# Two-layer hybrid block: gated recurrence, pooling, causal latent attention, normalised output

A Trainium2 kernel in Tile, and a series of changes to it. Each change is traced through the code, then its result is given.

The kernel runs two layers over 2048 positions in chunks of 512; each layer feeds a gated recurrence, a pooling branch and six-head causal attention into an output projection with a residual, and a last normalisation follows. Most matrix operands are split into high and low fp16, bf16 or fp32r parts, and several matmuls per product accumulate in one PSUM bank. For attention, `row_max` finds each query's maximum over permitted keys and stores its negative, scaled, in row 96 of the query tile; `scores` forms key-by-query scores, exponentiates them on ScalarE and multiplies by values into `acc`, and `finish` normalises, transposes and gates the result. Side work is written as Python generators that `spawn` and `tick` interleave, which fixes the code order of the instructions. Semaphores are derived from tile accesses, and tiles of one tag share a fixed number of slots, granted in code order at first write.

## The inputs

The reference program's inputs, by name, type and shape:

~~~text
x: float32 [1, 2048, 1024]
norm_g: float32 [2, 1024]
w_in: float32 [2, 1024, 2336]
conv_w: float32 [2, 4, 384]
conv_b: float32 [2, 384]
w_rg: float32 [2, 6, 64, 64]
b_rg: float32 [2, 384]
w_ig: float32 [2, 6, 64, 64]
b_ig: float32 [2, 384]
lru_lambda: float32 [2, 384]
q_norm_g: float32 [2, 384]
w_uq: float32 [2, 384, 576]
kv_norm_g: float32 [2, 256]
w_ukv: float32 [2, 256, 768]
w_pool: float32 [2, 4, 64, 64]
pool_scale: float32 [2, 256]
w_out: float32 [2, 1024, 1024]
final_norm_g: float32 [1024]
~~~

## The kernel

This version passes the check below. Parts that the changes do not touch are left out, as marked.

~~~python
import numpy as np
import concourse.bacc as bacc
import concourse.bass as bass
import concourse.tile as tile
from concourse import mybir
from concourse.bass_utils import run_bass_kernel_spmd
F32 = mybir.dt.float32
F32R = mybir.dt.float32r
F16 = mybir.dt.float16
BF16 = mybir.dt.bfloat16
I32 = mybir.dt.int32
AF = mybir.ActivationFunctionType
ALU = mybir.AluOpType
AX = mybir.AxisListType
PSUM = bass.MemoryType.PSUM
DRAM = bass.MemoryType.DRAM
L = 2
D = 1024
S = 2048
C = 512
NC = S // C
KD = D // 128
EPS = 1e-6
LN64 = float(np.log(64.0))
QK_SCALE = float(96.0 ** -0.5)
NZW = 6
LASTC = ((0, 256), (256, 512))
RATES = (6, 5, 5)
WARM = 34
PT = 4
YG = 4
NL = 17
HL = 1
QE = 2
MP = (2, 2, 2, 2)
UL = 3
FINE = 2
BANKS = {"mm": 3, "ax": 2, "sm": 1, "po": 1, "su": 1}
PAR = {}
NPAR = 0
# ... lines 41 to 43 left out
RUNITS = [((p, c), (p, c + 1)) for p in range(3) for c in range(0, NC, 2)]
MAGIC = float(0x5F3759DF)
VH = 129
VW = 6 * VH
QB = 129
def body(nc, tc, a, ctx):
    pool = lambda name, side, **kw: tc.tile_pool(name=name, bufs=1, side=side, reuse_waits="tile", **kw)
    cst = ctx.enter_context(pool("cst", "left"))
    big = ctx.enter_context(pool("big", "left"))
    zwp = ctx.enter_context(pool("zwp", "left"))
    tp = ctx.enter_context(pool("tp", "left"))
    psum = ctx.enter_context(tc.tile_pool(name="psum", bufs=1, space=PSUM))
    dram = ctx.enter_context(tc.tile_pool(name="dram", bufs=1, space=DRAM))
    zwt = [zwp.tile([128, 8 * VW], F16, name=f"zw{i}") for i in range(2)]
    def T(name, dt=F32):
        return tp.tile([128, 512], dt, tag="t", bufs=7, name=name)
    def PS(tag, name):
        return psum.tile([128, 512], F32, tag=tag, bufs=BANKS[tag], name=name)
    def dbg(key, shape):
        if key in a:
            return a[key]
        return dram.tile(shape, F32, name=key)
    idb = cst.tile([128, 128], BF16, name="idb")
    mkk = cst.tile([128, 128], BF16, name="mkk")
    mkq = cst.tile([128, 512], BF16, name="mkq")
    on22 = cst.tile([128, 128], F32R, name="on22")
    ones = on22[:].bitcast(F32)
    idt = cst.tile([128, 128], F32, name="idt")
    junk = cst.tile([128, 512], BF16, name="junk")
    tiny = cst.tile([128, 2], F32, name="tiny")
    gp = cst.tile([128, L, 3, 4], F32, name="gp")
    par = cst.tile([128, NPAR], F32, name="par")
    gs = cst.tile([128, L, KD], F32, name="gs")
    hsc = cst.tile([128, L, 2], F32, name="hsc")
    hinv = cst.tile([128, L], F32, name="hinv")
    gsq = cst.tile([128, L], F32, name="gsq")
    def view(name, *shape):
        o, n = PAR[name]
        v = par[:, o : o + n]
        if len(shape) == 2:
            return v.rearrange("p (a b) -> p a b", a=shape[0])
        if len(shape) == 3:
            return v.rearrange("p (a b c) -> p a b c", a=shape[0], b=shape[1])
        return v
    ng, prm, kg, qg = view("ng", L, KD), view("prm", L, 3, 8), view("kg", L, 2), view("qg", L, 3)
    pscl, fg, rcnt = view("pscl", L, 2), view("fg", KD), view("rcnt", 2, 17)
    one = T("one")
    nc.vector.memset(one[:, 0:128], 1.0)
    nc.vector.tensor_copy(on22[:], one[:, 0:128])
    nc.vector.memset(tiny[:, 0:1], 1e-30)
    nc.vector.memset(tiny[:, 1:2], LN64)
    nc.vector.memset(mkq[:], 0.0)
    def masks():
        idf = T("idf")
        nc.sync.dma_start(idf[:, 0:384], a["masks"])
        nc.vector.tensor_copy(idb[:], idf[:, 0:128])
        nc.vector.tensor_copy(idt[:], idf[:, 0:128])
        nc.vector.tensor_copy(mkq[:, 384:512], idf[:, 128:256])
        nc.vector.tensor_copy(mkk[:], idf[:, 256:384])
    def gate_params(room):
        o, n = PAR["prm"]
        nc.sync.dma_start(room[:, 0:n], a["par"][:, o : o + n])
        pr = room[:, 0:n].rearrange("p (a b c) -> p a b c", a=L, b=3)
        nc.vector.tensor_scalar(gp[:, :, :, 0:2], pr[:, :, :, 5:7], 0.5, None, ALU.mult)
        lam = pr[:, :, :, 7:8]
        sp = room[:, n : n + 15 * L].rearrange("p (a b c) -> p a b c", a=L, b=3)
        e_, y_, q_, w_, m_ = (sp[:, :, :, i : i + 1] for i in range(5))
        nc.scalar.activation(w_, lam, AF.Abs)
        nc.scalar.activation(e_, w_, AF.Exp, scale=-1.0)
        nc.vector.tensor_scalar(q_, e_, 2.0, None, ALU.add)
        nc.vector.reciprocal(q_, q_)
        nc.vector.tensor_tensor(y_, e_, q_, ALU.mult)
        nc.vector.tensor_tensor(q_, y_, y_, ALU.mult)
        nc.vector.tensor_scalar(w_, q_, 1.0 / 19.0, 1.0 / 17.0, ALU.mult, ALU.add)
        for d in (15.0, 13.0, 11.0, 9.0, 7.0, 5.0, 3.0, 1.0):
            nc.vector.tensor_tensor(w_, w_, q_, ALU.mult)
            nc.vector.tensor_scalar(w_, w_, 1.0 / d, None, ALU.add)
        nc.vector.tensor_tensor(w_, w_, y_, ALU.mult)
        nc.vector.tensor_scalar(m_, lam, -1.0, 0.0, ALU.mult, ALU.max)
        nc.vector.tensor_scalar(w_, w_, 2.0, None, ALU.mult)
        nc.vector.tensor_tensor(m_, m_, w_, ALU.add)
        nc.vector.tensor_scalar(gp[:, :, :, 2:3], m_, -4.0, None, ALU.mult)
        nc.vector.tensor_scalar(gp[:, :, :, 3:4], m_, 2.0, None, ALU.mult)
    side = []
    clock = [0]
    def step(item):
        try:
            item[0] = clock[0] + max(1, next(item[1]))
        except StopIteration:
            side.remove(item)
    def spawn(gen):
        item = [clock[0], gen]
        side.append(item)
        step(item)
    def tick():
        clock[0] += 1
        for item in list(side):
            if item[0] <= clock[0]:
                step(item)
    fine = []
    def between():
        if fine and next(fine[0], None) is None:
            fine.pop(0)
    def pow2(ss, out):
        hb = tp.tile([128, 2], I32, tag="p2h", bufs=4, name="hb")
        o = out.bitcast(I32)
        if ss.shape[1] > 1:
            nc.vector.tensor_reduce(out[:, 0:1], ss, AX.X, ALU.add)
            ss = out[:, 0:1]
        nc.vector.tensor_scalar(o[:, 0:1], ss.bitcast(I32), 24, None, ALU.logical_shift_right)
        nc.vector.tensor_scalar(hb[:, 0:1], o[:, 0:1], -1.0, 203.0, ALU.mult, ALU.add)
        nc.vector.tensor_scalar(hb[:, 1:2], o[:, 0:1], 51.0, None, ALU.add)
        nc.vector.tensor_scalar(o, hb[:], 23, None, ALU.logical_shift_left)
    def gains():
        ps = PS("sm", "pp")
        for l in range(L):
            nc.scalar.activation(junk[:, 0:KD], ng[:, l, :], AF.Square, accum_out=gsq[:, l : l + 1])
        nc.tensor.matmul(ps[:, 0:L], ones, gsq[:], start=True, stop=True)
        for l in range(L):
            pow2(ps[:, l : l + 1], hsc[:, l, :])
            nc.vector.tensor_scalar(gs[:, l, :], ng[:, l, :], hsc[:, l, 0:1], 2.0 ** -4, ALU.mult, ALU.mult)
            nc.vector.tensor_scalar(hinv[:, l : l + 1], hsc[:, l, 1:2], 2.0 ** 4, None, ALU.mult)
    def small(name, n=2, dt=F32, bufs=4):
        return cst.tile([128, n], dt, tag=name, bufs=bufs, name=name)
    def prep(srcs, gains, outs, sc, tag="sm", done=None):
        raws = []
        ssq = tp.tile([128, 8], F32, tag="ssq", bufs=4, name="ssq")
        for src in srcs:
            kp, n = src.shape[1], src.shape[2]
            raw = T("raw")
            r = raw[:, 0 : kp * n].rearrange("p (k n) -> p k n", k=kp)
            nc.sync.dma_start(r, src)
            raws.append((raw, r, kp, n))
        yield 1
        for i, (raw, r, kp, n) in enumerate(raws):
            if gains is not None:
                nc.gpsimd.tensor_tensor(r, r, gains[i].unsqueeze(2).broadcast_to([128, kp, n]), ALU.mult)
            nc.scalar.activation(
                junk[:, 0 : kp * n], raw[:, 0 : kp * n], AF.Square, accum_out=ssq[:, i : i + 1]
            )
        yield 1
        ps = PS(tag, "pp")
        n = len(raws)
        nc.tensor.matmul(ps[:, 0:n], ones, ssq[:, 0:n], start=True, stop=True)
        pow2(ps[:, 0:n], sc)
        for (raw, r, kp, n), (hi, lo) in zip(raws, outs):
            nc.scalar.activation(hi, r, AF.Copy, scale=sc[:, 0:1])
            nc.vector.scalar_tensor_tensor(lo, r, sc[:, 0:1], hi, ALU.mult, ALU.subtract)
        if done is not None:
            done()
    def halve(acc, hi, lo):
        nc.scalar.activation(hi, acc, AF.Copy)
        nc.vector.tensor_tensor(lo, acc, hi.bitcast(F32), ALU.subtract)
        return hi, lo
    def colsum(ps, parts):
        for n, x in enumerate(parts):
            nc.tensor.matmul(ps, on22[:], x, start=n == 0, stop=n == 1)
    def rsqrt_compact(psrc, n, post):
        tr = T("tr")
        w = psrc.shape[1]
        nc.vector.transpose(tr[:, 0:w], psrc)
        v = tp.tile([128, w // 32], F32, tag="rv", bufs=3, name="rv")
        y = tp.tile([128, w // 32], F32, tag="ry", bufs=8, name="ry")
        t = tp.tile([128, w // 32], F32, tag="rt", bufs=3, name="rt")
# ... lines 208 to 221 left out
    def spread(y, rb):
        nc.vector.transpose(
            rb.rearrange("p (b j) -> p b j", j=32), y[:].unsqueeze(2).broadcast_to([128, y.shape[1], 32])
        )
    ydr = [dbg(f"y{l}", [KD, 128, S]) for l in range(L)]
    sgd = [dbg(f"sg{l}", [3, 128, S]) for l in range(L)]
    krd = [dram.tile([NC, 32, 2, C], F16, name=f"kr{l}") for l in range(L)]
    wodr = [dram.tile([KD, 128, 2, KD, 128], F16, name=f"wo{l}") for l in range(L)]
    xdr = [dbg(f"x{l}", [KD, 128, S]) for l in range(L)]
    PASSES = ((0, 0), (0, 1), (1, 0))
    CS = [slice(c * C, (c + 1) * C) for c in range(NC)]
    swap = [(i + 16) % 32 for i in range(32)]
    def layer_start(l, rinv):
        zt = pool("zt", "right")
        st = {"l": l, "zw": {}, "zt": zt, "zp": zt.__enter__(), "x": a["xT"] if l == 0 else xdr[l - 1]}
        hab = [big.tile([128, 2, KD, S // 2], F16, tag=t, name="h" + t) for t in "AB"]
        st["h"] = lambda i, k, c: hab[c // 2][:, i, k, C * (c % 2) : C * (c % 2) + C]
        def LT(name, dt=F32):
            return st["zp"].tile([128, 528], dt, tag="l", bufs=NL, name=name)
# ... lines 241 to 283 left out
    ZSETS = ((0, 3, 15, 16, 17), (1, 4, 11, 13), (2, 5, 12, 14), (6, 7), (8, 9, 10))
    ZORDER = tuple(m for z in ZSETS for m in z)
# ... lines 286 to 291 left out
        def done():
            nc.vector.tensor_tensor(sc[:, 2:3], sc[:, 1:2], hinv[:, l : l + 1], ALU.mult)
            nc.vector.tensor_scalar(sc[:, 3:4], sc[:, 2:3], 0.5, None, ALU.mult)
# ... lines 295 to 318 left out
    def layer(st):
        l = st["l"]
        last = l + 1 == L
        LT = st["LT"]
# ... lines 323 to 326 left out
        lsa = mq.tile([128, 11, 528], F32, tag="cqh", name="lsa")
        lsb = mp.tile([128, 7, 528], F32, tag="ckh", name="lsb")
        ssy = cst.tile([128, NC, KD], F32, tag="ssy", bufs=2, name="ssy")
        def emit_y(y, k, c):
            nc.sync.dma_start(ydr[l][k, :, CS[c]], y)
            nc.scalar.activation(junk[:], y, AF.Square, accum_out=ssy[:, c, k : k + 1])
# ... lines 333 to 346 left out
        def lru_weights():
            for j in range(3):
                gr = T("gr")
                g3 = gr[:, 0:256].rearrange("p (g m) -> p g m", g=2)
                nc.sync.dma_start(g3, a["wg"][l, j])
                gw = mq.tile([128, 2, 2, 128], F32R, tag="wq", bufs=3, name="gw")
                nc.scalar.activation(gw[:, 0], g3, AF.Copy)
                nc.vector.tensor_tensor(gw[:, 1], g3, gw[:, 0].bitcast(F32), ALU.subtract)
                gws.append(gw)
        def parted(x):
            xs = LT("xa", F32R)[:, 0:C], LT("xb", F32R)[:, 0:C]
            for t, h, o in ((xs[0], slice(0, 64), slice(64, 128)), (xs[1], slice(64, 128), slice(0, 64))):
                nc.scalar.activation(t[h], x[h], AF.Copy)
                nc.vector.tensor_tensor(t[o], x[h], t[h].bitcast(F32), ALU.subtract)
            return xs
        halo = cst.tile([128, 3, 4], F32, tag="halo", bufs=1, name="halo")
        nc.vector.memset(halo[:], 0.0)
        def scratch(c, n):
            x = 6 * (c % 2) + n
            return lsa[:, x, 0:C] if x < 11 else lsb[:, x - 11, 0:C]
# ... lines 367 to 394 left out
        def lru_out(j, c, ps, sc):
            sg = scratch(c, 5)
            nc.scalar.activation(sg, ps[:], AF.Tanh, scale=sc[:, 3:4])
            nc.vector.scalar_tensor_tensor(sg, sg, 1.0, ps[:], ALU.add, ALU.mult)
            yield YG + 1
            tr, ti, tt, hsn = (scratch(c, n) for n in (1, 2, 3, 4))
            nc.vector.scalar_tensor_tensor(ti, tr, 0.5, ti, ALU.mult, ALU.mult)
            nc.vector.tensor_tensor_scan(hsn, tt, ti, halo[:, j, 3:4], ALU.mult, ALU.add)
            nc.vector.tensor_copy(halo[:, j, 3:4], hsn[:, C - 1 : C])
            nc.vector.scalar_tensor_tensor(sg, sg, sc[:, 3:4], hsn, ALU.mult, ALU.mult)
            emit_y(sg, j, c)
        pws = {}
        H = 15
        def pool_weights(j):
            gr = T("gr")
            nc.sync.dma_start(gr[:, 0:128], a["wp"][l, j])
            pw = LT("pw", F32R)[:, 0:256].rearrange("p (i m) -> p i m", i=2)
            nc.scalar.activation(pw[:, 0], gr[:, 0:128], AF.Copy)
            nc.vector.tensor_tensor(pw[:, 1], gr[:, 0:128], pw[:, 0].bitcast(F32), ALU.subtract)
            prev = tp.tile([128, 16], F32, tag="phalo", bufs=2, name="prev")
            nc.vector.memset(prev[:], 0.0)
            pws[j] = (pw, prev)
# ... lines 417 to 449 left out
        def pool_gate(j, c, ps, sc):
            sg = LT("sg")[:, 0:C]
            nc.scalar.activation(sg, ps[:], AF.Tanh, scale=sc[:, 3:4])
            nc.vector.scalar_tensor_tensor(sg, sg, 1.0, ps[:], ALU.add, ALU.mult)
            yf = small("yf", 1, bufs=4)
            nc.vector.tensor_tensor(yf[:], sc[:, 3:4], pscl[:, l, j : j + 1], ALU.mult)
            pg_[j, c] = (sg, yf, None)
            return
            yield
        hats = {}
        lat = {}
        def latent(kind, i, c, ps, sc):
            n = 2 if kind == "k" else 3
            if kind not in hats:
                nm = "ckh" if kind == "k" else "cqh"
                hats[kind] = (mp if kind == "k" else mq).tile([128, 2, n, S], F16, tag=nm, name=nm)
# ... lines 466 to 492 left out
        wr = mp.tile([128, 2, KD, 32], F16, tag="wr", name="wr")
        krt = mp.tile([128, 2, 512], F16, tag="krt", name="krt")
        def krope():
# ... lines 496 to 515 left out
            nc.gpsimd.tensor_tensor(kr, kr, ct, ALU.mult)
            nc.gpsimd.tensor_tensor(ksw, ksw, sn, ALU.mult)
            nc.vector.tensor_tensor(kr, kr, ksw, ALU.add)
            nc.scalar.activation(krt[:, 0, :], kr, AF.Copy)
            nc.vector.tensor_tensor(krt[:, 1, :], kr, krt[:, 0, :], ALU.subtract)
            nc.sync.dma_start(krd[l].rearrange("c r i x -> (c r) i x"), krt[:])
        wk = mp.tile([128, 2, 2, 384], F16, name="wk")
        wv = mp.tile([128, 2, 2, 384], F16, name="wv")
# ... lines 524 to 544 left out
        def value_weights():
            yield from prep(
                [a["wukv"][l, :, i : i + 1, 384:768] for i in range(2)],
                [kg[:, l, i : i + 1] for i in range(2)],
                [(wv[:, 0, i : i + 1, :], wv[:, 1, i : i + 1, :]) for i in range(2)],
                vsc[:],
            )
            nc.vector.tensor_scalar(gbf[:], gbf[:], 4.0, vsc[:, 1:2], ALU.mult, ALU.mult)
        def query_weights():
            ks = (slice(0, 2), slice(2, 3))
            for _ in range(3):
                wq.append(mq.tile([128, 2, 3, 192], F16, tag="wq", bufs=3, name="wq"))
            yield from prep(
                [a["wuq"][l, p, :, k, :] for p in range(3) for k in ks],
                [qg[:, l, k] for p in range(3) for k in ks],
                [(wq[p][:, 0, k, :], wq[p][:, 1, k, :]) for p in range(3) for k in ks],
                qsc[:],
            )
# ... lines 563 to 565 left out
        def attn_gate(j, c, ps, sc):
            sg = LT("sg")[:, 0:C]
            nc.scalar.activation(sg, ps[:], AF.Tanh, scale=sc[:, 3:4])
            nc.vector.scalar_tensor_tensor(sg, sg, 1.0, ps[:], ALU.add, ALU.mult)
            nc.sync.dma_start(sgd[l][j, :, CS[c]], sg)
            if c == 0:
                nc.vector.tensor_copy(gbf[:, j : j + 1], sc[:, 3:4])
            return
            yield
        kq = []
        def head_tiles(p, where, tag):
            t = where.tile([128, 2, 4, S], F16, tag=tag, name=f"kq{p}")
            kq.append(t)
            nc.gpsimd.memset(t[96:97, :, 0, :], 32768.0)
            for h in range(2):
                for i in range(2):
                    nc.sync.dma_start(
                        t[64:96, h, i, :].rearrange("r (c x) -> r c x", c=NC), krd[l][:, :, i, :].rearrange("c r x -> r c x")
                    )
        def split64(p, i, c, ps, scale):
            t = tp.tile([128, 2, 512], F16, tag="t", bufs=7, name="pq")
            nc.scalar.activation(t[:, 0, :], ps[:], AF.Copy, scale=scale)
            nc.vector.scalar_tensor_tensor(t[:, 1, :], ps[:], scale, t[:, 0, :], ALU.mult, ALU.subtract)
            for h in range(2):
                nc.sync.dma_start(kq[p][0:64, h, i : i + 2, CS[c]], t[64 * h : 64 * h + 64, :, :])
        def keys(p, c, tag):
            ps = PS(tag, "kps")
            for n in range(6):
                k, (i, j) = n // 3, PASSES[n % 3]
                nc.tensor.matmul(
                    ps[:], wk[:, i, k, 128 * p : 128 * p + 128], hats["k"][:, j, k, CS[c]], start=n == 0, stop=n == 5
                )
            split64(p, 0, c, ps, sig[:, 2:3])
        vt = [t[:].rearrange("p (t h x) -> p t h x", t=8, h=6) for t in zwt]
        def values_of(t, tag):
            ps = PS(tag, "vps")
            for n in range(6):
                k, (i, j) = n // 3, PASSES[n % 3]
                nc.tensor.matmul(
                    ps[:, 0:384], hats["k"][:, j, k, 128 * t : 128 * t + 128], wv[:, i, k, :],
                    start=n == 0, stop=n == 5,
# ... lines 607 to 609 left out
            if t % 8 == 0:
                nc.gpsimd.memset(vt[t // 8][:, :, :, 128:129], 1.0)
            nc.scalar.activation(v[:, :, 64:128], p3, AF.Copy, scale=2.0 ** -11)
            nc.vector.scalar_tensor_tensor(
                v[:, :, 0:64], p3, 2.0 ** -11, v[:, :, 64:128], ALU.mult, ALU.subtract
            )
        def query(p, c, tag):
            ps = PS(tag, "qps")
            for n in range(9):
                k, (i, j) = n // 3, PASSES[n % 3]
                nc.tensor.matmul(
                    ps[:], wq[p][:, i, k, 0:128], hats["q"][:, j, k, CS[c]], start=n == 0, stop=n == 8
                )
            split64(p, 2, c, ps, 2.0 ** -13)
        def q_rope(x, tag):
            units = RUNITS[x]
            ps = PS(tag, "qrp")
            ct, sn, qs = T("ct"), T("sn"), T("qsw")
            nc.sync.dma_start(ct[:], a["rq"][x, 0])
            nc.sync.dma_start(sn[:], a["rq"][x, 1])
            for n in range(9):
                k, (i, j) = n // 3, PASSES[n % 3]
                for u, (p, c) in enumerate(units):
                    nc.tensor.matmul(
                        ps[64 * u : 64 * u + 64, :],
                        wq[p][:, i, k, 128:192],
                        hats["q"][:, j, k, CS[c]],
                        start=n == 0,
                        stop=n == 8,
                        tile_position=(0, 64 * u),
                    )
            nc.vector.stream_shuffle(qs[:], ps[:], mask=swap)
            nc.vector.scalar_tensor_tensor(ct[:], ps[:], 2.0 ** -13, ct[:], ALU.mult, ALU.mult)
            nc.vector.scalar_tensor_tensor(sn[:], qs[:], 2.0 ** -13, sn[:], ALU.mult, ALU.mult)
            nc.vector.tensor_tensor(ct[:], ct[:], sn[:], ALU.add)
            t = tp.tile([128, 2, 512], F16, tag="t", bufs=7, name="pr")
            nc.scalar.activation(t[:, 0, :], ct[:], AF.Copy)
            nc.vector.tensor_tensor(t[:, 1, :], ct[:], t[:, 0, :], ALU.subtract)
            for g, (p, c, h) in enumerate([(p, c, h) for p, c in units for h in range(2)]):
                nc.sync.dma_start(kq[p][64:96, h, 2:4, CS[c]], t[32 * g : 32 * g + 32, :, :])
        def row_max(qc, p, per):
            t = kq[p]
            mx = tp.tile([128, 8, 4], F32, tag="mx", bufs=2, name="mx")
            segs = [(h, j, s) for h in range(2) for j in range(4) for s in range(qc + 1)]
            for x, (h, j, s) in enumerate(segs):
                q0 = qc * C + 128 * j
                n = C if s < qc else 128 * (j + 1)
                pm = PS("ax", "pm")
                nc.tensor.matmul(
                    pm[:, 0:n], t[0:96, h, 2, q0 : q0 + 128], t[0:96, h, 0, s * C : s * C + n], start=True, stop=True
                )
                m = mx[:, 4 * h + j, s : s + 1]
                if s < qc:
                    nc.vector.tensor_reduce(m, pm[:], AX.X, ALU.max)
                else:
                    nc.vector.tensor_tensor_reduce(
                        out=pm[:, 0:n], in0=pm[:, 0:n], in1=mkq[:, C - n : C], op0=ALU.add, op1=ALU.max,
                        scale=1.0, scalar=-3.0e38, accum_out=m,
                    )
                if x % per == per - 1 and x < len(segs) - 1:
                    yield 1
            nm = tp.tile([128, 8], F16, tag="nm", bufs=2, name="nm")
            if qc:
                m8 = tp.tile([128, 8], F32, tag="m8", bufs=2, name="m8")
                nc.vector.tensor_reduce(m8[:], mx[:, :, 0 : qc + 1], AX.X, ALU.max)
                src = m8[:]
            else:
                src = mx[:, :, 0]
            nc.vector.tensor_scalar(nm[:], src, -(2.0 ** -15), None, ALU.mult)
            yield 1
            for h in range(2):
                pr = PS("ax", "pr")
                for j in range(4):
                    nc.tensor.matmul(
                        pr[96:97, 128 * j : 128 * j + 128], nm[:, 4 * h + j : 4 * h + j + 1], idb[:],
                        start=True, stop=True, tile_position=(0, 96),
                    )
                nc.scalar.activation(t[96:97, h, 2, CS[qc]], pr[96:97, :], AF.Copy)
        units = [(qc, p) for qc in range(NC) for p in range(3)]
        maxed = set()
        def maxima(us, per):
            for u in us:
                while (u[1], u[0] // 2) not in have:
                    yield 1
                if u not in maxed:
                    yield from row_max(*u, per[u[0]])
                    maxed.add(u)
        def early():
            for t in range(6):
                values_of(t, "ax")
                yield 1
            head_tiles(0, big, "A")
            for c in range(NC):
                keys(0, c, "ax")
                yield 1
            for c in range(2):
                while lat.get(("q", c)) != "done":
                    yield 1
                query(0, c, "ax")
                yield 1
            q_rope(0, "ax")
            yield 1
            for qc in range(2):
                yield from row_max(qc, 0, 3)
                maxed.add((qc, 0))
        wosc = []
        def out_prep():
            ks = (slice(0, 4), slice(4, 8))
            for n in range(KD):
                sc = small("wosc", 2, bufs=8)
                parts = [tp.tile([128, 2, 4, 128], F16, tag="t", bufs=7, name="wp") for _ in ks]
                yield from prep(
                    [a["wout"][l, n, :, k, :] for k in ks], None, [(w[:, 0], w[:, 1]) for w in parts], sc[:]
                )
                for k, w in zip(ks, parts):
                    nc.sync.dma_start(wodr[l][n][:, :, k, :], w[:])
                wosc.append(sc)
                yield 3
# ... lines 728 to 737 left out
        }
        for g, (m, c) in enumerate(groups):
            if g < g1 and (g == 0 or (g + HL) % len(ZSETS[0]) == 0):
                nxt = (g + HL) // len(ZSETS[0]) + (1 if l == 0 else 2)
                if nxt < NC:
                    early_room = [lsb[:, 3 + n, 0:C] for n in range(4)] + [lsa[:, (7 + n) % 11, 0:C] for n in range(10)]
                    spawn(st["hstage"](nxt, True, early_room if l == 0 and nxt == 1 else None))
            for ev in events.get(g, ()):
                ev()
# ... lines 747 to 775 left out
        def bank():
            turn[0] += 1
            return ("mm", "po", "mm", "su", "sm")[turn[0] % 5]
# ... lines 779 to 795 left out
        pp = ppo.__enter__()
        wo, ap_ = {}, []
        def out_weights():
            for n in range(KD):
                w = ap_[0].tile([128, 2, KD, 128], F16, tag="wo", bufs=8, name="wo")
                nc.sync.dma_start(w[:], wodr[l][n])
                wo[n] = (w, wosc[n])
                yield 2
        ready = {}
        def finish(qc, p, acc):
            o = T("o")
            o4 = o[:].rearrange("p (j h d) -> p j h d", j=4, h=2)
            sg = T("sg")
            nc.sync.dma_start(sg[:], sgd[l][p, :, CS[qc]])
            r = tp.tile([128, 4, 2], F32, tag="rv", bufs=3, name="r")
            for h, a_ in enumerate(acc):
                nc.vector.reciprocal(r[:, :, h], a_[:, 64 : 3 * QB + 65 : QB])
                b3 = a_[:, 65 : 3 * QB + 65].rearrange("p (j x) -> p j x", j=3)
                nc.scalar.copy(o4[:, 0, h, :], a_[:, 0:64])
                nc.scalar.copy(o4[:, 1:4, h, :], b3[:, :, 64:128])
                nc.vector.tensor_tensor(o4[:, 1:4, h, :], o4[:, 1:4, h, :], b3[:, :, 0:64], ALU.add)
            o8 = o[:].rearrange("p (b d) -> p b d", b=8)
            nc.vector.tensor_tensor(
                o8, o8, r[:].rearrange("p j h -> p (j h)").unsqueeze(2).broadcast_to([128, 8, 64]), ALU.mult
            )
            yield 1
            pt = PS("ax", "pt")
            for j in range(4):
                nc.tensor.transpose(pt[:, 128 * j : 128 * j + 128], o[:, 128 * j : 128 * j + 128], idt[:])
            y = T("y")
            nc.vector.scalar_tensor_tensor(y[:], pt[:], gbf[:, p : p + 1], sg[:], ALU.mult, ALU.mult)
            emit_y(y[:], 3 + p, qc)
            ready[qc] = ready.get(qc, 0) + 1
        def scores(qc, p, kb, acc):
            t = kq[p]
            o = max(0, kb - 4 * qc) * 128
            qs = slice(qc * C + o, qc * C + C)
            ks = slice(kb * 128, kb * 128 + 128)
            diag = kb >= 4 * qc
            first, end = kb == 0, kb == 4 * qc + 3
            pw_ = pp.tile([128, 2, 512], F32, tag="p32", bufs=3, name="p32")
            ph = pw_[:].bitcast(BF16).rearrange("p h (n e) -> p h n e", e=2)[:, :, :, 1]
            pl = pp.tile([128, 2, 512], F16, tag="pl", bufs=2, name="pl")
            for h in range(2):
                ps = PS("mm", "sps")
                nc.tensor.matmul(ps[:, o:C], t[0:97, h, 0, ks], t[0:97, h, 2, qs], start=True, stop=False)
                nc.tensor.matmul(ps[:, o:C], t[0:96, h, 0, ks], t[0:96, h, 3, qs], start=False, stop=False)
                nc.tensor.matmul(ps[:, o:C], t[0:96, h, 1, ks], t[0:96, h, 2, qs], start=False, stop=not diag)
                if diag:
                    nc.tensor.matmul(ps[:, o : o + 128], idb[:], mkk[:], start=False, stop=True)
                nc.scalar.activation(pw_[:, h, o:C], ps[:, o:C], AF.Exp, scale=sig[:, 4:5], bias=tiny[:, 1:2])
            nc.vector.tensor_tensor(pl[:, :, o:C], pw_[:, :, o:C], ph[:, :, o:C], ALU.subtract)
            parts = (ph, pl)
            def values():
                if first:
                    acc.extend(PS(tag, "av") for tag in ("po", "su"))
                for n, part in enumerate(parts):
                    for h in range(2):
                        v = vt[kb // 8][:, kb % 8, 2 * p + h, :]
                        for j in range(o // 128, 4):
                            w, c = part[:, h, 128 * j : 128 * j + 128], QB * j
                            lo = j > 0 and n == 0
                            nc.tensor.matmul(
                                acc[h][:, c - 64 * lo : c + 65], w, v[:, 64 - 64 * lo : QB],
                                start=first and n == 0 and j == 0, stop=end and n == 1 and j == 3,
                            )
                            if j == 0 and n == 0:
                                nc.tensor.matmul(acc[h][:, 0:64], w, v[:, 0:64], start=False, stop=False)
                if end:
                    spawn(finish(qc, p, acc))
            return values
        rinv = [None] * NC
        hurry = []
        def outproj(c, rate, tags, yb, keep=None):
            ysc = small("ysc", 2, bufs=2)
            ps = PS("ax", "pp")
            nc.tensor.matmul(ps[:, 0:KD], ones, ssy[:, c, :], start=True, stop=True)
            pow2(ps[:, 0:KD], ysc[:])
            for k in range(0, KD, 2):
                yr = [T("yr"), T("yr")]
                for e in range(2):
                    nc.sync.dma_start(yr[e][:], ydr[l][k + e, :, CS[c]])
                yield 1
                for e in range(2):
                    nc.scalar.activation(yb[:, 0, k + e, :], yr[e][:], AF.Copy, scale=ysc[:, 0:1])
                    nc.vector.scalar_tensor_tensor(
                        yb[:, 1, k + e, :], yr[e][:], ysc[:, 0:1], yb[:, 0, k + e, :], ALU.mult, ALU.subtract
                    )
            while c and rinv[c - 1] is None:
                yield 1
            if keep is not None:
                yield from outproj_last(c, rate, yb, ysc, keep)
                return
            acc = tp.tile([128, 512], F32, tag="acc", bufs=1, name="acc")
            q = 0
            for n in range(KD):
                while n not in wo:
                    yield 1
                w, sc = wo[n]
                f = small("of", 1, bufs=4)
                nc.vector.tensor_tensor(f[:], sc[:, 1:2], ysc[:, 1:2], ALU.mult)
                ps = PS("mm" if hurry else tags[n % len(tags)], "ops")
                for m in range(3 * KD):
                    k, (i, j) = m // 3, PASSES[m % 3]
                    nc.tensor.matmul(
                        ps[:], w[:, i, k, :], yb[:, j, k, :], start=m == 0, stop=m == 3 * KD - 1
                    )
                    q += 1
                    if not hurry and q % rate == 0:
                        yield 1
                xr = T("xr")
                nc.sync.dma_start(xr[:], xsrc[n, :, CS[c]])
                nc.vector.scalar_tensor_tensor(xr[:], ps[:], f[:, 0:1], xr[:], ALU.mult, ALU.add)
                nc.sync.dma_start(xdr[l][n, :, CS[c]], xr[:])
                if n == 0:
                    nc.scalar.activation(acc[:], xr[:], AF.Square)
                else:
                    sq = T("sq")
                    nc.scalar.activation(sq[:], xr[:], AF.Square)
                    nc.vector.tensor_tensor(acc[:], acc[:], sq[:], ALU.add)
            parts = halve(acc[:], T("sqh", F32R)[:], T("sql", F32R)[:])
            yield 1
            ps = PS("ax", "pn")
            colsum(ps[:], parts)
            rinv[c] = rsqrt_compact(ps[:], D, 1.0)
        def outproj_last(c, rate, yb, ysc, keep):
            xf, fs = keep(), small("ol", KD, bufs=1)
            for n in range(KD):
                nc.sync.dma_start(xf[:, n, :], xsrc[n, :, CS[c]])
                while n not in wo:
                    yield 1
                nc.vector.tensor_tensor(fs[:, n : n + 1], wo[n][1][:, 1:2], ysc[:, 1:2], ALU.mult)
            q = 0
            for lo, hi in LASTC:
                s, g = slice(lo, hi), slice(c * C + lo, c * C + hi)
                acc = tp.tile([128, 512], F32, tag="acc", bufs=1, name="acc")
                for n in range(KD):
                    ps = PS("mm", "ops")
                    for m in range(3 * KD):
                        k, (i, j) = m // 3, PASSES[m % 3]
                        nc.tensor.matmul(
                            ps[:, s], wo[n][0][:, i, k, :], yb[:, j, k, s],
                            start=m == 0, stop=m == 3 * KD - 1,
                        )
                        q += 1
                        if not hurry and q % rate == 0:
                            yield 1
                    x = xf[:, n, s]
                    nc.vector.scalar_tensor_tensor(x, ps[:, s], fs[:, n : n + 1], x, ALU.mult, ALU.add)
                    if n == 0:
                        nc.scalar.activation(acc[:, s], x, AF.Square)
                    else:
                        sq = T("sq")
                        nc.scalar.activation(sq[:, s], x, AF.Square)
                        if n < KD - 1:
                            nc.vector.tensor_tensor(acc[:, s], acc[:, s], sq[:, s], ALU.add)
                    nc.scalar.activation(x, x, AF.Copy, scale=fg[:, n : n + 1])
                ps = PS("ax", "pn")
                nc.tensor.matmul(ps[:, s], ones, acc[:, s], start=True, stop=False)
                nc.tensor.matmul(ps[:, s], ones, sq[:, s], start=False, stop=True)
                y = rsqrt_compact(ps[:, s], D, 1.0)
                rb = T("rb")
                spread(y, rb[:, s])
                for n in range(0, KD, 2):
                    x = xf[:, n : n + 2, s]
                    nc.vector.tensor_tensor(
                        x, x, rb[:, s].unsqueeze(1).broadcast_to([128, 2, hi - lo]), ALU.mult
                    )
                    nc.sync.dma_start(a["out"][n : n + 2, :, g].rearrange("n p s -> p n s"), x)
        def final(c):
            rb = T("rb")[:]
            spread(rinv[c], rb)
            for k in range(KD):
                xk = T("xk")
                nc.sync.dma_start(xk[:], xdr[l][k, :, CS[c]])
                yield 1 if c == NC - 2 else 3
                nc.vector.scalar_tensor_tensor(xk[:], xk[:], fg[:, k : k + 1], rb, ALU.mult, ALU.mult)
                nc.sync.dma_start(a["out"][k, :, CS[c]], xk[:])
        xsrc = st["x"]
        fp_ = []
        def keep():
            return fp_[0].tile([128, KD, C], F32, tag="x", bufs=1, name="xf")
        def out_stream():
            for c in range(NC - 1):
                while ready.get(c, 0) < 3:
                    yield 1
                yb = ap_[0].tile([128, 2, KD, C], F16, tag="yb", bufs=1, name="yb")
                yield from outproj(c, RATES[c], ("sm",), yb)
                if last:
                    yield 1
                    spawn(final(c))
        def later_queries():
            for p, x in ((2, 0), (0, 1), (1, 1), (2, 1))[QE - 2 :]:
                for c in range(2 * x, 2 * x + 2):
                    query(p, c, ("sm", "mm")[c % 2])
                    yield 1
                q_rope(2 * p + x, "sm")
                have.add((p, x))
                yield 1
# ... lines 995 to 1021 left out
        yb3 = big.tile([128, 2, KD, C], F16, tag="B", name="yb3")
# ... lines 1023 to 1039 left out
            def starts():
                yield 2
                yield from nst["hstage"](0, True)
                yield from nst["hstage"](1, True)
            def weights(ms):
                for m in ms:
                    yield from zweight(nst, m, "ax")
# ... lines 1047 to 1077 left out
def arrange(x, norm_g, w_in, conv_w, conv_b, w_rg, b_rg, w_ig, b_ig, lru_lambda,
            q_norm_g, w_uq, kv_norm_g, w_ukv, w_pool, pool_scale, w_out, final_norm_g):
    f = np.float32
    A = lambda v: np.ascontiguousarray(np.asarray(v))
# ... lines 1082 to 1131 left out
    two = lambda t, c: np.tile(t[:, C * c : C * c + C], (2, 1))
# ... lines 1133 to 1146 left out
def launch(nc, ins, outs):
    from contextlib import ExitStack
    a = {}
    for k, v in ins.items():
        a[k] = nc.dram_tensor(k, v.shape, F32, kind="ExternalInput").ap()
    for k, s in outs.items():
        a[k] = nc.dram_tensor(k, s, F32, kind="ExternalOutput").ap()
    with tile.TileContext(nc) as tc, ExitStack() as ctx:
        body(nc, tc, a, ctx)
    if not nc.is_finalized():
        nc.finalize()
def kernel(**arrays):
    ins = arrange(**arrays)
    nc = bacc.Bacc("TRN2", target_bir_lowering=False, num_devices=1)
    launch(nc, ins, {"out": [KD, 128, S]})
    r = run_bass_kernel_spmd(nc, [ins], core_ids=[0])
    out = r.results[0]["out"]
    return np.ascontiguousarray(out.reshape(D, S).T)[None]
~~~

## The check

Each version is built for the chip and then run in the instruction-level simulator with its race detector on. The run must end, and the outputs must be finite and agree with the reference within bounds. A version can fail by a data race (a PSUM bank conflict among them), a semaphore race, a deadlock, NaN or inf, wrong values, a read of memory that it has not written, or a refusal by the build. The simulator fills memory that was never written with NaN and refuses most reads of bytes that still belong to an earlier tile. Tile gives a tile its slot at its first write; tiles of one tag take their slots in the order in which the code first writes them, while other ready work may be reordered; a deadlock over slots is found when the kernel is built.

## Change 1, to the kernel above

~~~diff
--- before.py
+++ after.py
@@ -71,6 +71,7 @@
     idt = cst.tile([128, 128], F32, name="idt")
     junk = cst.tile([128, 512], BF16, name="junk")
     tiny = cst.tile([128, 2], F32, name="tiny")
+    nm = cst.tile([128, 32], F16, name="nm")
     gp = cst.tile([128, L, 3, 4], F32, name="gp")
     par = cst.tile([128, NPAR], F32, name="par")
     gs = cst.tile([128, L, KD], F32, name="gs")
@@ -649,7 +650,7 @@
                 nc.sync.dma_start(kq[p][64:96, h, 2:4, CS[c]], t[32 * g : 32 * g + 32, :, :])
         def row_max(qc, p, per):
             t = kq[p]
-            mx = tp.tile([128, 8, 4], F32, tag="mx", bufs=2, name="mx")
+            mx = tp.tile([128, 8, 4], F32, tag="mx", bufs=1, name="mx")
             segs = [(h, j, s) for h in range(2) for j in range(4) for s in range(qc + 1)]
             for x, (h, j, s) in enumerate(segs):
                 q0 = qc * C + 128 * j
@@ -668,23 +669,23 @@
                     )
                 if x % per == per - 1 and x < len(segs) - 1:
                     yield 1
-            nm = tp.tile([128, 8], F16, tag="nm", bufs=2, name="nm")
             if qc:
-                m8 = tp.tile([128, 8], F32, tag="m8", bufs=2, name="m8")
+                m8 = tp.tile([128, 8], F32, tag="m8", bufs=1, name="m8")
                 nc.vector.tensor_reduce(m8[:], mx[:, :, 0 : qc + 1], AX.X, ALU.max)
                 src = m8[:]
             else:
                 src = mx[:, :, 0]
-            nc.vector.tensor_scalar(nm[:], src, -(2.0 ** -15), None, ALU.mult)
-            yield 1
+            nc.vector.tensor_scalar(nm[:, 0:8], src, -(2.0 ** -15), None, ALU.mult)
+            nt = tp.tile([128, 32], F16, tag="nt", bufs=2, name="nt")
+            nc.vector.transpose(nt[:], nm[:])
+            nd = dram.tile([128, 32], F16, name=f"nm{l}_{qc}_{p}")
+            nc.sync.dma_start(nd[:], nt[:])
+            rows = nd[:].rearrange("(g r) x -> r g x", g=4)
             for h in range(2):
-                pr = PS("ax", "pr")
-                for j in range(4):
-                    nc.tensor.matmul(
-                        pr[96:97, 128 * j : 128 * j + 128], nm[:, 4 * h + j : 4 * h + j + 1], idb[:],
-                        start=True, stop=True, tile_position=(0, 96),
-                    )
-                nc.scalar.activation(t[96:97, h, 2, CS[qc]], pr[96:97, :], AF.Copy)
+                nc.sync.dma_start(
+                    t[96:97, h, 2, CS[qc]].rearrange("o (j g x) -> o j g x", j=4, g=4),
+                    rows[4 * h : 4 * h + 4].unsqueeze(0),
+                )
         units = [(qc, p) for qc in range(NC) for p in range(3)]
         maxed = set()
         def maxima(us, per):
@@ -808,16 +809,18 @@
             sg = T("sg")
             nc.sync.dma_start(sg[:], sgd[l][p, :, CS[qc]])
             r = tp.tile([128, 4, 2], F32, tag="rv", bufs=3, name="r")
-            for h, a_ in enumerate(acc):
-                nc.vector.reciprocal(r[:, :, h], a_[:, 64 : 3 * QB + 65 : QB])
-                b3 = a_[:, 65 : 3 * QB + 65].rearrange("p (j x) -> p j x", j=3)
-                nc.scalar.copy(o4[:, 0, h, :], a_[:, 0:64])
-                nc.scalar.copy(o4[:, 1:4, h, :], b3[:, :, 64:128])
-                nc.vector.tensor_tensor(o4[:, 1:4, h, :], o4[:, 1:4, h, :], b3[:, :, 0:64], ALU.add)
-            o8 = o[:].rearrange("p (b d) -> p b d", b=8)
-            nc.vector.tensor_tensor(
-                o8, o8, r[:].rearrange("p j h -> p (j h)").unsqueeze(2).broadcast_to([128, 8, 64]), ALU.mult
-            )
+            n = 3 * QB + 65
+            raw = [T("ar"), T("ar")]
+            for a_, w in zip(acc, raw):
+                nc.scalar.copy(w[:, 0:n], a_[:, 0:n])
+            for h, w in enumerate(raw):
+                nc.vector.reciprocal(r[:, :, h], w[:, 64:n:QB])
+                b3 = w[:, 65:n].rearrange("p (j x) -> p j x", j=3)
+                nc.vector.tensor_tensor(b3[:, :, 64:128], b3[:, :, 64:128], b3[:, :, 0:64], ALU.add)
+                nc.vector.tensor_tensor(
+                    o4[:, 1:4, h, :], b3[:, :, 64:128], r[:, 1:4, h].unsqueeze(2).broadcast_to([128, 3, 64]), ALU.mult
+                )
+                nc.scalar.activation(o4[:, 0, h, :], w[:, 0:64], AF.Copy, scale=r[:, 0, h : h + 1])
             yield 1
             pt = PS("ax", "pt")
             for j in range(4):
~~~

The change sends the negated row maxima in `row_max` through a 32-column `nm`, a transpose and a DRAM tile instead of matmuls, cuts `mx` and `m8` to one buffer, and has `finish` copy `acc` to SBUF first. Two things are to be checked: whether `rows` delivers each maximum to its own query column of `t[96:97]`, and whether every column of `nm` that the transpose reads has been written.

`nc.vector.tensor_scalar(nm[:, 0:8], src, -(2.0 ** -15), None, ALU.mult)` puts head `h`, query block `j` in column 4h+j, with query 128j+p on partition p. The Vector engine transposes in 32×32 blocks, as the Trainium skill's page "VectorE: DVE Perf Modes" states, so row 32g+4h+j, column x of `nt` holds partition 32g+x, column 4h+j of `nm`. `rows[4 * h : 4 * h + 4]` runs over (j, g, x), and the destination column is 128j+32g+x. Each maximum reaches its own query.

`nm = cst.tile([128, 32], F16, name="nm")` is new with the change, and the change gives it one write, the `tensor_scalar` into columns 0 to 7. `nc.vector.transpose(nt[:], nm[:])` reads columns 0 to 31. In the first `row_max`, 24 of the 32 columns on every partition are therefore read unwritten.

Those columns become rows 32g+8 to 32g+31 of `nd`, and the two DMAs take only r = 0 to 7, so a chip's result would not change. The simulator's rule on unwritten memory is broken at the transpose.

Verdict: it reads memory that it has not written, or goes out of bounds.

Result: the version read memory that it had not written, or went out of bounds.

~~~text
RuntimeError: Attempt to read data for sbuf tensor nm_81 (id: 15) accessed memory that's partially uninitialized
~~~

## Change 2, to the kernel above

~~~diff
--- before.py
+++ after.py
@@ -808,16 +808,18 @@
             sg = T("sg")
             nc.sync.dma_start(sg[:], sgd[l][p, :, CS[qc]])
             r = tp.tile([128, 4, 2], F32, tag="rv", bufs=3, name="r")
-            for h, a_ in enumerate(acc):
-                nc.vector.reciprocal(r[:, :, h], a_[:, 64 : 3 * QB + 65 : QB])
-                b3 = a_[:, 65 : 3 * QB + 65].rearrange("p (j x) -> p j x", j=3)
-                nc.scalar.copy(o4[:, 0, h, :], a_[:, 0:64])
-                nc.scalar.copy(o4[:, 1:4, h, :], b3[:, :, 64:128])
-                nc.vector.tensor_tensor(o4[:, 1:4, h, :], o4[:, 1:4, h, :], b3[:, :, 0:64], ALU.add)
-            o8 = o[:].rearrange("p (b d) -> p b d", b=8)
-            nc.vector.tensor_tensor(
-                o8, o8, r[:].rearrange("p j h -> p (j h)").unsqueeze(2).broadcast_to([128, 8, 64]), ALU.mult
-            )
+            n = 3 * QB + 65
+            raw = [T("ar"), T("ar")]
+            for a_, w in zip(acc, raw):
+                nc.scalar.copy(w[:, 0:n], a_[:, 0:n])
+            for h, w in enumerate(raw):
+                nc.vector.reciprocal(r[:, :, h], w[:, 64:n:QB])
+                b3 = w[:, 65:n].rearrange("p (j x) -> p j x", j=3)
+                nc.vector.tensor_tensor(b3[:, :, 64:128], b3[:, :, 64:128], b3[:, :, 0:64], ALU.add)
+                nc.vector.tensor_tensor(
+                    o4[:, 1:4, h, :], b3[:, :, 64:128], r[:, 1:4, h].unsqueeze(2).broadcast_to([128, 3, 64]), ALU.mult
+                )
+                nc.scalar.activation(o4[:, 0, h, :], w[:, 0:64], AF.Copy, scale=r[:, 0, h : h + 1])
             yield 1
             pt = PS("ax", "pt")
             for j in range(4):
~~~

The change makes `finish` copy both `acc` banks into two `ar` tiles in SBUF and do the reciprocal, the add of the halves and the scaling from there. Two things are to be checked: whether the seven slots of tag `t` can serve `sg`, both `ar` tiles and `o` without a circular wait, and whether the in-place add on `b3` leaves every denominator and numerator at the columns read.

Slots of tag `t` go out in code order, so, as far as tag `t` alone decides, a tile whose readers all precede a request frees its slot without that request. `finish` first writes `sg`, two `ar` tiles and then `o`, with no yield between, and reads both `ar` for the last time before `yield 1`. When `o` asks, its own `finish` holds three slots. Of printed generators suspended at a yield, another `o` is freed by transposes, `yr` by writes to `yb`, and `xk` by its multiply and store. Another `sg`, awaiting `y`, the `rb` of `final`, and the two `raw` of `out_prep`, awaiting `wp`, need later slots. A `final` follows an `outproj` that has waited for all of `wo`, hence for every `wosc`, so `rb` and those `raw` do not meet. With one other `finish` suspended, at most six of seven are tied, so `o` gets one, both `ar` go free, and no circle closes.

`n` is 452, and `values` fills columns 0 to 451. Block 0 has its numerator in 0:64. Block j ≥ 1 has its halves from 129j−64 and 129j. Denominators stand at 64, 193, 322 and 451, exactly `w[:, 64:n:QB]`. `b3` starts at 65; the add writes inner columns 64:128, while denominators sit at inner column 128 and were already read. Every value stands where it is used.

Verdict: it passes the check.

Result: the version passed the check.

## Change 3, to the kernel above

This one passes the check and is taken as given; a later change starts from it.

~~~diff
--- before.py
+++ after.py
@@ -71,6 +71,7 @@
     idt = cst.tile([128, 128], F32, name="idt")
     junk = cst.tile([128, 512], BF16, name="junk")
     tiny = cst.tile([128, 2], F32, name="tiny")
+    nm = cst.tile([128, 32], F16, name="nm")
     gp = cst.tile([128, L, 3, 4], F32, name="gp")
     par = cst.tile([128, NPAR], F32, name="par")
     gs = cst.tile([128, L, KD], F32, name="gs")
@@ -91,6 +92,7 @@
     nc.vector.memset(one[:, 0:128], 1.0)
     nc.vector.tensor_copy(on22[:], one[:, 0:128])
     nc.vector.memset(tiny[:, 0:1], 1e-30)
+    nc.vector.memset(nm[:], 0.0)
     nc.vector.memset(tiny[:, 1:2], LN64)
     nc.vector.memset(mkq[:], 0.0)
     def masks():
@@ -649,7 +651,7 @@
                 nc.sync.dma_start(kq[p][64:96, h, 2:4, CS[c]], t[32 * g : 32 * g + 32, :, :])
         def row_max(qc, p, per):
             t = kq[p]
-            mx = tp.tile([128, 8, 4], F32, tag="mx", bufs=2, name="mx")
+            mx = tp.tile([128, 8, 4], F32, tag="mx", bufs=1, name="mx")
             segs = [(h, j, s) for h in range(2) for j in range(4) for s in range(qc + 1)]
             for x, (h, j, s) in enumerate(segs):
                 q0 = qc * C + 128 * j
@@ -668,23 +670,23 @@
                     )
                 if x % per == per - 1 and x < len(segs) - 1:
                     yield 1
-            nm = tp.tile([128, 8], F16, tag="nm", bufs=2, name="nm")
             if qc:
-                m8 = tp.tile([128, 8], F32, tag="m8", bufs=2, name="m8")
+                m8 = tp.tile([128, 8], F32, tag="m8", bufs=1, name="m8")
                 nc.vector.tensor_reduce(m8[:], mx[:, :, 0 : qc + 1], AX.X, ALU.max)
                 src = m8[:]
             else:
                 src = mx[:, :, 0]
-            nc.vector.tensor_scalar(nm[:], src, -(2.0 ** -15), None, ALU.mult)
-            yield 1
+            nc.vector.tensor_scalar(nm[:, 0:8], src, -(2.0 ** -15), None, ALU.mult)
+            nt = tp.tile([128, 32], F16, tag="nt", bufs=2, name="nt")
+            nc.vector.transpose(nt[:], nm[:])
+            nd = dram.tile([128, 32], F16, name=f"nm{l}_{qc}_{p}")
+            nc.sync.dma_start(nd[:], nt[:])
+            rows = nd[:].rearrange("(g r) x -> r g x", g=4)
             for h in range(2):
-                pr = PS("ax", "pr")
-                for j in range(4):
-                    nc.tensor.matmul(
-                        pr[96:97, 128 * j : 128 * j + 128], nm[:, 4 * h + j : 4 * h + j + 1], idb[:],
-                        start=True, stop=True, tile_position=(0, 96),
-                    )
-                nc.scalar.activation(t[96:97, h, 2, CS[qc]], pr[96:97, :], AF.Copy)
+                nc.sync.dma_start(
+                    t[96:97, h, 2, CS[qc]].rearrange("o (j g x) -> o j g x", j=4, g=4),
+                    rows[4 * h : 4 * h + 4].unsqueeze(0),
+                )
         units = [(qc, p) for qc in range(NC) for p in range(3)]
         maxed = set()
         def maxima(us, per):
~~~

## Change 4, on top of change 3

~~~diff
--- before.py
+++ after.py
@@ -810,16 +810,18 @@
             sg = T("sg")
             nc.sync.dma_start(sg[:], sgd[l][p, :, CS[qc]])
             r = tp.tile([128, 4, 2], F32, tag="rv", bufs=3, name="r")
-            for h, a_ in enumerate(acc):
-                nc.vector.reciprocal(r[:, :, h], a_[:, 64 : 3 * QB + 65 : QB])
-                b3 = a_[:, 65 : 3 * QB + 65].rearrange("p (j x) -> p j x", j=3)
-                nc.scalar.copy(o4[:, 0, h, :], a_[:, 0:64])
-                nc.scalar.copy(o4[:, 1:4, h, :], b3[:, :, 64:128])
-                nc.vector.tensor_tensor(o4[:, 1:4, h, :], o4[:, 1:4, h, :], b3[:, :, 0:64], ALU.add)
-            o8 = o[:].rearrange("p (b d) -> p b d", b=8)
-            nc.vector.tensor_tensor(
-                o8, o8, r[:].rearrange("p j h -> p (j h)").unsqueeze(2).broadcast_to([128, 8, 64]), ALU.mult
-            )
+            n = 3 * QB + 65
+            raw = [T("ar"), T("ar")]
+            for a_, w in zip(acc, raw):
+                nc.scalar.copy(w[:, 0:n], a_[:, 0:n])
+            for h, w in enumerate(raw):
+                nc.vector.reciprocal(r[:, :, h], w[:, 64:n:QB])
+                b3 = w[:, 65:n].rearrange("p (j x) -> p j x", j=3)
+                nc.vector.tensor_tensor(b3[:, :, 64:128], b3[:, :, 64:128], b3[:, :, 0:64], ALU.add)
+                nc.vector.tensor_tensor(
+                    o4[:, 1:4, h, :], b3[:, :, 64:128], r[:, 1:4, h].unsqueeze(2).broadcast_to([128, 3, 64]), ALU.mult
+                )
+                nc.scalar.activation(o4[:, 0, h, :], w[:, 0:64], AF.Copy, scale=r[:, 0, h : h + 1])
             yield 1
             pt = PS("ax", "pt")
             for j in range(4):
~~~

The change makes `finish` copy each `acc` bank into an `ar` tile in SBUF and compute the reciprocals, the sum of the halves and the normalised `o4` from those copies. Two things are to be checked: whether the slices of `w` and `r` pair each query block and head with its own numerator and denominator, and whether tag `t` has slots enough for the two added tiles beside its other users.

In `values`, the stationary operand is a 128-query block, so partitions of `acc[h]` are queries. Block 0 has its numerator in columns 0:64 and its denominator in 64. Block j ≥ 1 has low values from 129j−64, high values from 129j and the denominator at 129j+64. `n` = 452 covers columns 0 to 451, all written when `kb` is 0. `w[:, 64:n:QB]` takes 64, 193, 322 and 451 into `r[:, :, h]`. `b3` is three groups of 129 from column 65, so its index 0 is block 1, matching `r[:, 1:4, h]` and `o4[:, 1:4, h, :]`; block 0 pairs `w[:, 0:64]` with `r[:, 0, h : h + 1]`.

Tag `t` has seven slots. `finish` first writes `sg`, two `ar` tiles and `o` in one stretch without a yield: four at once. The `ar` tiles return after `o` is written, and `y` makes three. In the version it starts from, `row_max` draws on `mx`, `m8` and `nt`, not on `t`. Of printed suspended generators, another `sg`, which needs `y`, `rb`, which serves later `xk`, and the two `raw` of `out_prep`, which need `wp`, depend on later slots. A `final` starts after `out_prep` has filled `wosc`, so `rb` and those `raw` do not meet. Four and three fit in seven.

Verdict: it passes the check.

Result: the version passed the check.

## Change 5, to the kernel above

~~~diff
--- before.py
+++ after.py
@@ -840,10 +840,13 @@
                 ps = PS("mm", "sps")
                 nc.tensor.matmul(ps[:, o:C], t[0:97, h, 0, ks], t[0:97, h, 2, qs], start=True, stop=False)
                 nc.tensor.matmul(ps[:, o:C], t[0:96, h, 0, ks], t[0:96, h, 3, qs], start=False, stop=False)
-                nc.tensor.matmul(ps[:, o:C], t[0:96, h, 1, ks], t[0:96, h, 2, qs], start=False, stop=not diag)
-                if diag:
-                    nc.tensor.matmul(ps[:, o : o + 128], idb[:], mkk[:], start=False, stop=True)
+                nc.tensor.matmul(ps[:, o:C], t[0:96, h, 1, ks], t[0:96, h, 2, qs], start=False, stop=True)
                 nc.scalar.activation(pw_[:, h, o:C], ps[:, o:C], AF.Exp, scale=sig[:, 4:5], bias=tiny[:, 1:2])
+            if kb >= 4 * qc:
+                pd = pw_[:, :, o : o + 128]
+                nc.gpsimd.affine_select(
+                    pd, pd, [[0, 2], [1, 128]], ALU.is_ge, 0.0, base=0, channel_multiplier=-1
+                )
             nc.vector.tensor_tensor(pl[:, :, o:C], pw_[:, :, o:C], ph[:, :, o:C], ALU.subtract)
             parts = (ph, pl)
             def values():
~~~

The change drops the `mkk` matmul from `scores` and instead zeroes the masked entries of the diagonal block of `pw_` after the `Exp`, with a GpSimd `affine_select`. Two things are to be checked: whether the predicate over partition and column keeps exactly the entries with query at or after key, and whether an unmasked score above its row's maximum leaves only zero for `ph` and `pl` to read.

`t[0:97, h, 0, ks]` is the stationary operand, so partitions of `ps` are keys and columns are queries. For `kb >= 4 * qc`, `o` is 128(kb − 4qc): column x of the block is query 128·kb + x, and partition p is key 128·kb + p. `[[0, 2], [1, 128]]` with `base=0` and `channel_multiplier=-1` gives x − p for both heads, and `ALU.is_ge` keeps x ≥ p. The predicate is the causal one.

`row_max` adds `mkq` before its maximum, so row 96 subtracts a maximum over permitted keys only. With the `mkk` matmul gone, a masked entry enters `Exp` as its score minus that maximum, a difference without an upper bound: query 0 has only its own key in the maximum, and 127 later keys in the block. The bias is `LN64` = 4.16, so a scaled excess above 84.6 passes 88.7, where exp leaves fp32. `Exp` then writes inf into `pw_`.

`affine_select` comes after both activations. Its fill of 0.0 would cover the entry before `ph` and `pl` are read, so the check's rule against inf is what breaks, at the `Exp` output.

Verdict: it produces NaN or inf.

Result: the version produced NaN or inf.

~~~text
NonfiniteError: dt.float32@sps_4875_set:[[512, 128], [1, 512]]_acted has 32 nonfinite elements, 0.048828125%
~~~

## Change 6, on top of change 2

~~~diff
--- before.py
+++ after.py
@@ -64,7 +64,6 @@
             return a[key]
         return dram.tile(shape, F32, name=key)
     idb = cst.tile([128, 128], BF16, name="idb")
-    mkk = cst.tile([128, 128], BF16, name="mkk")
     mkq = cst.tile([128, 512], BF16, name="mkq")
     on22 = cst.tile([128, 128], F32R, name="on22")
     ones = on22[:].bitcast(F32)
@@ -99,7 +98,6 @@
         nc.vector.tensor_copy(idb[:], idf[:, 0:128])
         nc.vector.tensor_copy(idt[:], idf[:, 0:128])
         nc.vector.tensor_copy(mkq[:, 384:512], idf[:, 128:256])
-        nc.vector.tensor_copy(mkk[:], idf[:, 256:384])
     def gate_params(room):
         o, n = PAR["prm"]
         nc.sync.dma_start(room[:, 0:n], a["par"][:, o : o + n])
@@ -833,7 +831,6 @@
             o = max(0, kb - 4 * qc) * 128
             qs = slice(qc * C + o, qc * C + C)
             ks = slice(kb * 128, kb * 128 + 128)
-            diag = kb >= 4 * qc
             first, end = kb == 0, kb == 4 * qc + 3
             pw_ = pp.tile([128, 2, 512], F32, tag="p32", bufs=3, name="p32")
             ph = pw_[:].bitcast(BF16).rearrange("p h (n e) -> p h n e", e=2)[:, :, :, 1]
@@ -842,10 +839,13 @@
                 ps = PS("mm", "sps")
                 nc.tensor.matmul(ps[:, o:C], t[0:97, h, 0, ks], t[0:97, h, 2, qs], start=True, stop=False)
                 nc.tensor.matmul(ps[:, o:C], t[0:96, h, 0, ks], t[0:96, h, 3, qs], start=False, stop=False)
-                nc.tensor.matmul(ps[:, o:C], t[0:96, h, 1, ks], t[0:96, h, 2, qs], start=False, stop=not diag)
-                if diag:
-                    nc.tensor.matmul(ps[:, o : o + 128], idb[:], mkk[:], start=False, stop=True)
+                nc.tensor.matmul(ps[:, o:C], t[0:96, h, 1, ks], t[0:96, h, 2, qs], start=False, stop=True)
                 nc.scalar.activation(pw_[:, h, o:C], ps[:, o:C], AF.Exp, scale=sig[:, 4:5], bias=tiny[:, 1:2])
+            if kb >= 4 * qc:
+                pd = pw_[:, :, o : o + 128]
+                nc.gpsimd.affine_select(
+                    pd, pd, [[0, 2], [1, 128]], ALU.is_ge, 0.0, base=0, channel_multiplier=-1
+                )
             nc.vector.tensor_tensor(pl[:, :, o:C], pw_[:, :, o:C], ph[:, :, o:C], ALU.subtract)
             parts = (ph, pl)
             def values():
~~~

The change removes `mkk` and its matmul in `scores`, and zeroes the masked part of the diagonal block of `pw_` after the `Exp` with `affine_select` on GpSimd. Two things are to be checked: whether masked scores, now exponentiated against a maximum that excludes them, are always replaced by zero before `ph` and `pl` are read, and whether pattern, `base` and `channel_multiplier` reproduce the causal mask for both heads.

`row_max` masks its diagonal block with `in1=mkq[:, C - n : C]` before `op1=ALU.max`, so the value that row 96 subtracts covers permitted keys only. In the version it starts from, the `mkk` matmul lowered the masked entries inside `ps`; now the three product matmuls alone fill it. For column x of a diagonal block, 127 − x later keys reach `Exp` as score minus a maximum that never saw them, a difference that can be positive without limit. The activation adds `LN64` = 4.16, and fp32 exp overflows past 88.7, so a scaled excess over 84.6 makes `Exp` write inf into `pw_`.

`pd` takes columns `o` to `o + 128` of both heads. The step 0 over heads, step 1 over columns and −1 per partition give query minus key, since `qc * C + o` equals 128·kb there, and `ALU.is_ge` keeps the causal half. The mask itself is right.

The select follows the activation, so the inf already stands. The fill of 0.0 would hide it from `ph` and `pl`, and a chip's later readers would be unharmed, but the version breaks the check's rule against inf.

Verdict: it produces NaN or inf.

Result: the version produced NaN or inf.

~~~text
NonfiniteError: dt.float32@sps_4873_set:[[512, 128], [1, 512]]_acted has 32 nonfinite elements, 0.048828125%
~~~
